# A change to a kernel

A Trainium2 kernel in raw Bass. Each change is traced through the code before it is run; then its result is given, and at the end why.

## The inputs

From the reference program:

~~~python
D_MODEL = 1024
BATCH = 1
SEQ = 256
DEPTH = 1
N_MEM = 256
SSD_EXPAND = 2
D_INNER = SSD_EXPAND * D_MODEL
SSD_HEAD_DIM = 64
SSD_HEADS = D_INNER // SSD_HEAD_DIM
SSD_GROUPS = 4
SSD_STATE = 128
CONV_WIDTH = 4
SSD_CHUNK = 128
XBC_DIM = D_INNER + 2 * SSD_GROUPS * SSD_STATE
MLA_HEADS = 16
QK_NOPE_DIM = 64
QK_ROPE_DIM = 32
QK_HEAD_DIM = QK_NOPE_DIM + QK_ROPE_DIM
V_HEAD_DIM = 64
Q_LORA_RANK = 384
KV_LORA_RANK = 256
ROPE_THETA = 10000.0
Q_BLOCK = 128
XA_HEADS = 4
XA_HEAD_DIM = D_MODEL // XA_HEADS
N_EXPERT_GROUPS = 4
EXPERTS_PER_GROUP = 8
N_EXPERTS = N_EXPERT_GROUPS * EXPERTS_PER_GROUP
TOP_K = 2
D_EXPERT = 256
RMS_EPS = 1e-6
IN_SPLITS = (D_INNER, XBC_DIM, SSD_HEADS, Q_LORA_RANK, KV_LORA_RANK, QK_ROPE_DIM, D_MODEL, D_MODEL)
IN_PROJ_DIM = D_INNER + XBC_DIM + SSD_HEADS + Q_LORA_RANK + KV_LORA_RANK + QK_ROPE_DIM + 2 * D_MODEL
PLE_DIM = 256
MIX_WIDTH = D_MODEL
HG_WIDTH = D_MODEL // 2
HG_HEADS = 4
HG_DK = HG_WIDTH // HG_HEADS
HG_CHUNK = 64
def setup_inputs(seed=0):
    out = dict(first_inputs(seed))
    for name, value in second_inputs(seed + 1).items():
        if name != "x":
            out[name + "_2"] = value
    return out
def setup_inputs(seed=0):
    import zlib
    import numpy as np
    out = dict(_drawn_inputs(seed))
    spreads = {}
    factors = {'ssd_norm': 3.183,
     'q_a_norm': 8.0,
     'kv_a_norm': 4.364,
     'norm_xattn': 5.792,
     'norm_mem': 3.575,
     'b_router_group': 22.523,
     'b_router_expert': 25.839,
     'hg_out_norm_2': 2.814,
     'norm_moe': 6.75,
     'sb_out_norm_2': 2.807}
    for name, (base, spread) in spreads.items():
        noise = np.random.default_rng([zlib.crc32(name.encode()), seed]).standard_normal(out[name].shape)
        drawn = base * np.exp(spread * noise) if base else spread * noise
        out[name] = jnp.asarray(drawn.astype(out[name].dtype))
    for name, factor in factors.items():
        out[name] = (out[name] * factor).astype(out[name].dtype)
    return out
~~~

## The kernel

This version passes the check below. Parts that the changes do not touch are left out, as marked.

~~~python
import numpy as np
import concourse.bass as bass
from concourse import mybir
F32 = mybir.dt.float32
F32R = mybir.dt.float32r
I32 = mybir.dt.int32
U8 = mybir.dt.uint8
ALU = mybir.AluOpType
ACT = mybir.ActivationFunctionType
AX = mybir.AxisListType
KB = 1024
NEG = -1.0e30
EPS = 1e-6
NRAW = 4
NSPL = 3
PIECE = 2048
def flat(x):
    if x is None:
        return []
    if isinstance(x, list):
        return [t for y in x for t in flat(y)]
    return [x]
class Prog:
    ENGINES = ("pe", "act", "dve", "pool", "sp")
    def __init__(self):
        self.q = {e: [] for e in self.ENGINES}
        self.held = {e: [] for e in self.ENGINES}
        self.count = {}
    def put(self, e, fn, after, chain=True):
        waits = flat(after) + self.held[e]
        self.held[e] = []
        if chain and e in ("act", "dve", "pool") and self.q[e]:
            waits.append((e, len(self.q[e]) - 1))
        self.q[e].append((fn, waits, None))
        return e, len(self.q[e]) - 1
    def dma(self, out, in_, sem, after=None, eng="sp"):
        waits = flat(after) + self.held[eng]
        self.held[eng] = []
        self.count[sem] = self.count.get(sem, 0) + 16
        self.q[eng].append((lambda e: e.dma_start(out, in_), waits, sem))
        return "dma", sem, self.count[sem]
    def last(self):
        return [(e, len(self.q[e]) - 1) for e in ("pe", "act", "dve", "pool") if self.q[e]]
    def barrier(self):
        for e in ("pe", "act", "dve", "pool"):
            self.held[e] += [t for t in self.last() if t[0] != e]
    def act(self, out, in_, func, after=None, chain=True, **kw):
        return self.put("act", lambda e: e.activation(out, in_, func, **kw), after, chain)
    def tt(self, out, a, b, op, after=None, chain=True):
        return self.put("dve", lambda e: e.tensor_tensor(out, a, b, op), after, chain)
    def ts(self, out, a, s1, s2, op0, op1=None, after=None):
        if op1 is None:
            return self.put("dve", lambda e: e.tensor_scalar(out, a, s1, None, op0), after)
        return self.put("dve", lambda e: e.tensor_scalar(out, a, s1, s2, op0, op1), after)
    def stt(self, out, a, s, b, op0, op1, after=None):
        return self.put("dve", lambda e: e.scalar_tensor_tensor(out=out, in0=a, scalar=s, in1=b, op0=op0, op1=op1), after)
    def red(self, out, a, op, after=None):
        return self.put("dve", lambda e: e.tensor_reduce(out, a, AX.X, op), after)
    def copy(self, out, a, after=None):
        return self.put("dve", lambda e: e.tensor_copy(out, a), after)
    def mm(self, out, lhsT, rhs, start=True, stop=True, after=None, loose=False):
        return self.put("pe", lambda e: e.matmul(out, lhsT, rhs, start=start, stop=stop, skip_group_check=loose), after)
    def tr(self, out, in_, ident, after=None):
        return self.put("pe", lambda e: e.transpose(out, in_, ident), after)
    def emit(self, nc, sems):
        need = {e: set() for e in self.ENGINES}
        plans = {}
        for e in self.ENGINES:
            seen, plan = {}, []
            for fn, waits, sem in self.q[e]:
                best = {}
                for t in waits:
                    key, n = (t[0], t[1]) if t[0] != "dma" else (("dma", t[1]), t[2])
                    if key == e and e in ("pe", "sp"):
                        continue
                    if n == "all":
                        n = self.count[t[1]]
                    best[key] = max(best.get(key, -1), n)
                todo = []
                for key, n in best.items():
                    if seen.get(key, -1) < n:
                        seen[key] = n
                        todo.append((key, n))
                        if isinstance(key, str):
                            need[key].add(n)
                plan.append((fn, todo, sem))
            plans[e] = plan
        value = {}
        for e in self.ENGINES:
            n, value[e] = 0, {}
            for i in sorted(need[e]):
                n += 1
                value[e][i] = n
        def run(e, eng):
            for i, (fn, todo, sem) in enumerate(plans[e]):
                for key, n in todo:
                    if isinstance(key, str):
                        eng.wait_ge(sems[key], value[key][n])
                    else:
                        eng.wait_ge(sems[key[1]], n)
                ins = fn(eng)
                if sem is not None:
                    ins.then_inc(sems[sem], 16)
                elif i in need[e]:
                    ins.then_inc(sems[e], 1)
        return run
class Weights:
    def __init__(self, P, raw, hi, lo, seq):
        self.P, self.raw, self.hi, self.lo, self.seq = P, raw, hi, lo, seq
        self.rec = []
        self.nload = self.nsplit = self.i = 0
        self.split_tok, self.load_tok, self.free_tok = {}, {}, {}
    def _load(self, j):
        views, n = self.seq[j][:2]
        s = j % NRAW
        tok = None
        for off, a, b, v in views:
            dst = self.raw[s][:, off:off + a * b].rearrange("p (a b) -> p a b", a=a) if len(views) == 1 else None
            if dst is None:
                tot = sum(x[2] for x in views)
                dst = self.raw[s][:, 0:a * tot].rearrange("p (a b) -> p a b", a=a)[:, :, off:off + b]
            tok = self.P.dma(dst, v, f"w{s}", after=self.split_tok.get(j - NRAW))
        self.load_tok[j] = tok
    def _split(self, j):
        n, maps = self.seq[j][1:]
        s, d = j % NRAW, j % NSPL
        raw, hi, lo = self.raw[s], self.hi[d], self.lo[d]
        for dst, src in maps or [(lambda x: x[:, 0:n], lambda x: x[:, 0:n])]:
            t = self.P.act(dst(hi), src(raw), ACT.Copy, after=[self.load_tok[j], self.free_tok.get(j - NSPL)], chain=False)
            self.split_tok[j] = self.P.tt(dst(lo), src(raw), dst(hi).bitcast(F32), ALU.subtract,
                                          after=[t, self.load_tok[j], self.free_tok.get(j - NSPL)], chain=False)
    def ahead(self):
        while self.nsplit < len(self.seq) and self.nsplit <= self.i + 2 and \
                (self.nsplit < NSPL or self.nsplit - NSPL in self.free_tok):
            while self.nload < len(self.seq) and self.nload <= self.nsplit:
                self._load(self.nload)
                self.nload += 1
            self._split(self.nsplit)
            self.nsplit += 1
        while self.nload < len(self.seq) and self.nload - NRAW < self.nsplit:
            self._load(self.nload)
            self.nload += 1
    def next(self, views, maps=None, out=None):
        kt, cols = views[0][1], sum(v[2] for v in views)
        n = kt * cols
        assert n <= PIECE
        self.rec.append((views, n, maps))
        if self.seq is None:
            i = self.i
            self.i += 1
            self.free_tok[i] = None
            d = 0
            tok = None
        else:
            i = self.i
            self.ahead()
            self.i += 1
            d = i % NSPL
            tok = self.split_tok[i]
        n = out or n
        assert n <= PIECE
        h = self.hi[d][:, 0:n].rearrange("p (a b) -> p a b", a=kt)
        l = self.lo[d][:, 0:n].rearrange("p (a b) -> p a b", a=kt)
        return h, l, tok, i
    def free(self, i, tok):
        self.free_tok[i] = tok
class Banks:
    def __init__(self, P, banks):
        self.P, self.banks, self.i = P, banks, 0
        self.tok = [None] * len(banks)
    def get(self, among=None):
        among = among or range(len(self.banks))
        among = list(among)
        b = among[self.i % len(among)]
        self.i += 1
        t, self.tok[b] = self.tok[b], None
        return b, self.banks[b], t
    def free(self, b, tok):
        self.tok[b] = flat(tok)
NCONST = 8
def constants():
    p = np.arange(128)
    ident = np.eye(128, dtype=np.float32)
# ... lines 184 to 186 left out
    tri = (p[:, None] >= p[None, :]).astype(np.float32)
# ... lines 188 to 197 left out
    cst = np.concatenate([ident, qk, sl, st, tri, perm, extra], axis=1)
    masks = np.zeros((128, 7, 128), np.float32)
    for i in range(7):
        L = 2 << i
        same = (p[:, None] // L) == (p[None, :] // L)
        masks[:, i, :] = same & ((p[:, None] % L) < L // 2) & ((p[None, :] % L) >= L // 2)
    reset = np.tile((np.arange(1024) % 64 != 0).astype(np.float32)[None, :], (128, 1))
    return {"c_mat": cst, "c_masks": masks.reshape(128, 7 * 128), "c_reset": reset}
def program(nc, I, out, P, mem, seq, taps=None):
    sb = mem["sb"]
    W = Weights(P, mem["raw"], mem["hi"], mem["lo"], seq)
    B = Banks(P, mem["ps"])
    def tap(name, ap, after):
        if taps is not None:
            t = P.dma(taps[name], ap, "taps", after=after)
            for e in ("pe", "act", "dve"):
                P.held[e].append(t)
    def kp(v, kt):
        return v.rearrange("(k p) n -> p k n", p=128)
    XUh, XUl, H, T8, T8b = mem["XUh"], mem["XUl"], mem["H"], mem["T8"], mem["T8b"]
    cst, ones = mem["cst"], mem["ones"]
    ident = cst[:, 0:128]
    n_qk, n_sl, n_st, tri, perm = (cst[:, 128 * i:128 * (i + 1)] for i in range(1, 6))
    invf, iota = cst[:, 768:769], cst[:, 776:808]
    masks = mem["masks"]
    vec = mem["vec"]
    small = mem["small"]
    R = mem["R"]
# ... lines 226 to 270 left out
    for j in range(2):
        t_dsk = P.copy(dsk[64 * j:64 * j + 64, :],
                       d32[64 * j:64 * j + 64, :].rearrange("p (i two) -> p two i", two=2)[:, j, :], after=[t_c])
    def split(h, l, src, after):
        t = P.act(h, src, ACT.Copy, after=after)
        return P.tt(l, src, h.bitcast(F32), ALU.subtract, after=[t] + flat(after))
    def rstd(src, nt, D, after):
        sq = T8[:, 0:nt, :]
        t = P.act(sq, src[:, 0:nt, :], ACT.Square, after=after)
        b, ps, tf = B.get()
        for k in range(nt):
            tm = P.mm(ps[:, 0:256], ones[:, :], sq[:, k, :], k == 0, k == nt - 1, after=[t, tf, t_ones])
        r = mem["rs"]
        t = P.act(r[:, 0, :], ps[:, 0:256], ACT.Ln, after=[tm, t_eps], scale=1.0 / D, bias=epsc)
        B.free(b, t)
        t = P.act(r[:, 1, :], r[:, 0, :], ACT.Exp, scale=-0.5)
        return r[:, 1, :], t
    def norm(src, nt, D, gain, dst, after):
        r, t = rstd(src, nt, D, after)
        for k in range(nt):
            t2 = P.stt(dst[:, k, :], src[:, k, :], gain[:, k:k + 1], r, ALU.mult, ALU.mult, after=[t, after])
        return t2
    def norm_split(src, nt, D, gain, h, l, after):
        t = norm(src, nt, D, gain, T8b, after)
        return split(h, l, T8b[:, 0:nt, :], [t])
    def triple(ps, h, l, xh, xl, kt, first, last, after, k0=0, loose=False, hl=None):
        for k in range(kt):
            st, sp = first and k == 0, last and k == kt - 1
            P.mm(ps, h(k), xh(k), st, False, after=after, loose=loose)
            P.mm(ps, h(k), xl(k), False, False, loose=loose)
            t = P.mm(ps, l(k), xh(k), False, sp, loose=loose)
        return t
    def linear(w, c0, ncol, xh, xl, kt, ready, evac, k_cols=256):
        for c in range(c0, c0 + ncol, k_cols):
            h, l, tw, i = W.next([(0, kt, k_cols, kp(w, kt)[:, :, c:c + k_cols])])
            b, ps, tf = B.get()
            nt = k_cols // 128
            for j in range(nt):
                t = triple(ps[:, 256 * j:256 * j + 256], lambda k: h[:, k, 128 * j:128 * j + 128],
                           lambda k: l[:, k, 128 * j:128 * j + 128], lambda k: xh[:, k, :], lambda k: xl[:, k, :],
                           kt, True, True, [tw, tf, ready])
            W.free(i, t)
            B.free(b, evac((c - c0) // 128, nt, ps[:, 0:256 * nt].rearrange("p (t n) -> p t n", t=nt), t))
    def linear_tok(w, c0, ncol, xh, xl, kt, ready, evac):
        for c in range(c0, c0 + ncol, 256):
            h, l, tw, i = W.next([(0, kt, 256, kp(w, kt)[:, :, c:c + 256])])
            b, ps, tf = B.get()
            for j in range(2):
                t = triple(ps[:, 256 * j:256 * j + 256], lambda k: xh[:, k, 128 * j:128 * j + 128],
                           lambda k: xl[:, k, 128 * j:128 * j + 128], lambda k: h[:, k, :], lambda k: l[:, k, :],
                           kt, True, True, [tw, tf, ready])
            W.free(i, t)
            B.free(b, evac(c - c0, ps[:, :].rearrange("p (t n) -> p t n", t=2), t))
    def transposes(dst, srcs, after):
        toks = []
        for g in range(0, len(srcs), 4):
            b, ps, tf = B.get()
            n = min(4, len(srcs) - g)
            for j in range(n):
                t = P.tr(ps[:, 128 * j:128 * j + 128], srcs[g + j], ident, after=[after, tf, t_c])
            t = P.copy(dst(g, n), ps[:, 0:128 * n].rearrange("p (a n) -> p a n", a=n), after=[t])
            B.free(b, t)
            toks.append(t)
        return toks[-1]
    b, ps, tf = B.get()
# ... lines 336 to 339 left out
    toks = []
    for d0 in range(0, 8, 2):
        b, ps, tf = B.get()
# ... lines 343 to 347 left out
    t_h = t
# ... lines 349 to 354 left out
    TWO = 2.0 * np.pi
# ... lines 356 to 359 left out
    MAGIC = 12582912.0
# ... lines 361 to 379 left out
    h, l, tw, i = W.next([(0, 8, 32, kp(w_in, 8)[:, :, 5120:5152])], rep4, 1024)
    b, ps, tf = B.get()
# ... lines 382 to 396 left out
    b, ps, tf = B.get()
# ... lines 398 to 406 left out
    def ev_lora(f, n, ps, t, base):
        for j in range(n):
            d, k = dest[base + j]
            t = P.copy(d[:, k, :], ps[:, j, :], after=[t])
        return t
    linear(w_in, 5152, 512, xh, xl, 8, t_u, lambda f, n, ps, t: ev_lora(f, n, ps, t, f))
    b, ps, tf = B.get()
    for j, (c, n, m) in enumerate(((5664, 128, None), (5792, 32, rep4))):
        h, l, tw, i = W.next([(0, 8, n, kp(w_in, 8)[:, :, c:c + n])], m, 1024)
# ... lines 416 to 423 left out
    BT, CT = R("BT", [128, 4, 256], F32, 0), R("CT", [128, 4, 256], F32, 4 * KB)
# ... lines 425 to 430 left out
    acc_tok = [None] * 4
    def ev_conv(ch, n, ps, t, put):
        toks = []
        for j in range(n):
# ... lines 435 to 457 left out
    b, ps, tf = B.get()
# ... lines 459 to 472 left out
    M = R("M", [128, 2, 8, 128], F32, 64 * KB)
    CE = R("CE", [128, 8, 128], F32, 72 * KB)
# ... lines 475 to 497 left out
        b, ps, tf = B.get()
# ... lines 499 to 510 left out
        b, ps, tf = B.get()
# ... lines 512 to 529 left out
    def ev_z(f, n, ps, t):
        s = (f // 2) % 2
        t = P.act(sz[:, 2 * s:2 * s + n, :], ps, ACT.Silu, after=[t, zt[s]])
        zt[s] = P.tt(xs[:, f:f + n, :], xs[:, f:f + n, :], sz[:, 2 * s:2 * s + n, :], ALU.mult, after=[t])
        return t
    zt = [t_y, t_y]
    linear(w_in, 0, 2048, xh, xl, 8, t_u, ev_z)
    t_z = zt[1]
# ... lines 538 to 542 left out
    G = R("G", [128, 8, 256], F32, 0)
    t_g = [None]
    def ev_gate(f, n, ps, t):
        t_g[0] = P.act(G[:, f:f + n, :], ps, ACT.Sigmoid, after=[t])
        return t_g[0]
    linear(w_in, 5824, 1024, xh, xl, 8, t_u, ev_gate)
    def ev_ssd(f, n, ps, t):
        t_g[0] = P.tt(G[:, f:f + n, :], G[:, f:f + n, :], ps, ALU.mult, after=[t, t_g0])
        return t_g[0]
# ... lines 552 to 571 left out
        h, l, tw, i = W.next([(0, 3, 384, kp(wq, 3)[:, :, 384 * q:384 * q + 384])], qmap)
        h, l = (x.rearrange("p a b -> p (a b)") for x in (h, l))
        b, ps, tf = B.get()
# ... lines 575 to 577 left out
        t2 = P.act(qn[:, 2 * q:2 * q + 2, :], ps[:, :].rearrange("p (a n) -> p a n", a=2), ACT.Copy, after=[t])
        B.free(b, t2)
        b, ps, tf = B.get()
# ... lines 581 to 588 left out
        h, l, tw, i = W.next([(0, 2, 1024, kp(wkv, 2)[:, :, 1024 * q:1024 * q + 1024])], kvmap)
# ... lines 590 to 610 left out
        b, ps, tf = B.get()
# ... lines 612 to 627 left out
    SC = 96.0 ** -0.5
# ... lines 629 to 643 left out
        ta = P.stt(Pm0[:, :, :], p0[:, :].rearrange("p (a n) -> p a n", a=4), SC, nqk4, ALU.mult, ALU.add, after=[t0, t_ptr])
# ... lines 645 to 672 left out
        b, ps, tf = B.get()
# ... lines 674 to 684 left out
    def ev_gate2(f, n, ps, t):
        t_g[0] = P.act(G2[:, f:f + n, :], ps, ACT.Sigmoid, after=[t])
        return t_g[0]
# ... lines 688 to 690 left out
    def ev_mla(f, n, ps, t):
        t = P.tt(G2[:, f:f + n, :], G2[:, f:f + n, :], ps, ALU.mult, after=[t, t_g0])
        P.tt(G[:, f:f + n, :], G[:, f:f + n, :], G2[:, f:f + n, :], ALU.add, after=[t_gs])
        t_g[0] = t_mx[0] = split(MXh[:, f:f + n, :], MXl[:, f:f + n, :], G[:, f:f + n, :], P.last())
        return t
    t_mx = [None]
    linear(I["w_mla_out"][0], 0, 1024, OAh, OAl, 8, t_oa, ev_mla)
    def ev_res(f, n, ps, t):
        t_g[0] = P.tt(H[:, f:f + n, :], H[:, f:f + n, :], ps, ALU.add, after=[t])
        return t_g[0]
    linear(I["w_o"][0], 0, 1024, MXh, MXl, 8, t_mx[0], ev_res)
    t_h = t_g[0]
# ... lines 703 to 707 left out
        b, ps, tf = B.get()
# ... lines 709 to 719 left out
    def ev_to(dst):
        def ev(f, n, ps, t):
            t_g[0] = P.act(dst[:, f:f + n, :], ps, ACT.Copy, after=[t])
            return t_g[0]
        return ev
    def ev_tok(dst):
        def ev(c, ps, t):
            t_g[0] = P.act(dst[:, :, c:c + 256], ps, ACT.Copy, after=[t])
            return t_g[0]
        return ev
# ... lines 730 to 734 left out
    PXT = [R(f"PXT{j}", [128, 4, 256], F32, (24 + 4 * j) * KB) for j in range(2)]
    OXh, OXl = R("OXh", [128, 8, 256], F32R, 0), R("OXl", [128, 8, 256], F32R, 8 * KB)
    toks = []
# ... lines 738 to 762 left out
        b, ps, tf = B.get()
# ... lines 764 to 770 left out
    t_h = t_g[0]
    tap("h2", H[:, :, :], t_h)
    P.barrier()
    t_xt = norm_split(H, 8, 1024, col["norm_moe"], XUh[:, :, :], XUl[:, :, :], [t_h])
    CBt = R("CBt", [128, 32, 256], F32, 0)
    lg = R("lg", [128, 2, 40], F32, 32 * KB)
    rt = R("rt", [128, 256], F32, 33 * KB)
    comb = R("comb", [128, 2, 128], F32, 34 * KB)
    combT = R("combT", [128, 256], F32, 35 * KB)
    h, l, tw, i = W.next([(0, 8, 4, kp(I["w_router_group"][0], 8)), (4, 8, 32, kp(I["w_router_expert"][0], 8))])
    b, ps, tf = B.get()
# ... lines 782 to 789 left out
    def first_of(dst, v, mx, n, s):
        P.ts(dst, v, mx, None, ALU.is_equal)
        P.ts(s, dst, -1000.0, 1000.0, ALU.mult, ALU.add)
        P.tt(s, s, iota[:, 0:n], ALU.add)
        P.red(rt[:, 255:256], s, ALU.min)
        return P.ts(dst, iota[:, 0:n], rt[:, 255:256], None, ALU.is_equal)
    tzc = P.put("dve", lambda e: e.memset(comb[:, :, :], 0.0), None)
    for j in range(2):
        gl, el = lg[:, j, 0:4], lg[:, j, 4:36]
        gm, ng, gs, gw = (rt[:, i:i + 1] for i in range(0, 4))
        og, s4, e4 = rt[:, 8:12], rt[:, 12:16], rt[:, 16:20]
        ein, o1, o2, s8, ea = rt[:, 24:32], rt[:, 32:40], rt[:, 40:48], rt[:, 48:56], rt[:, 56:64]
        m1, m2, dl, w2, w1, dn = (rt[:, i:i + 1] for i in range(64, 70))
        big = rt[:, 96:128].rearrange("p (g e) -> p g e", g=4)
        P.red(gm, gl, ALU.max)
# ... lines 805 to 817 left out
        first_of(o2, ea, m2, 8, s8)
        t = P.tt(dl, m2, m1, ALU.subtract)
        t = P.act(w2, dl, ACT.Exp, after=[t])
        P.ts(dn, w2, 1.0, None, ALU.add, after=[t])
        P.put("dve", lambda e, w1=w1, dn=dn: e.reciprocal(w1, dn), None)
        P.tt(w1, w1, gw, ALU.mult)
        P.tt(w2, w2, w1, ALU.mult)
        P.ts(o1, o1, w1, None, ALU.mult)
        P.stt(o1, o2, w2, o1, ALU.mult, ALU.add)
        t = P.tt(comb[:, j, 0:32].rearrange("p (g e) -> p g e", g=4), o1.unsqueeze(1).broadcast_to([128, 4, 8]),
                 og.unsqueeze(2).broadcast_to([128, 4, 8]), ALU.mult)
    b, ps, tf = B.get()
    for j in range(2):
        t2 = P.tr(ps[:, 128 * j:128 * j + 128], comb[:, j, :], ident, after=[t, tf])
    t = P.copy(combT[:, :], ps[:, 0:256], after=[t2])
    B.free(b, t)
    tap("combT", combT[0:32, :], t)
    for q in range(16):
        b, ps, tf = B.get()
        for j in range(2):
            e = 2 * q + j
            t2 = P.mm(ps[:, 256 * j:256 * j + 256], ident[0:32, e:e + 1].broadcast_to([32, 128]), combT[0:32, :], after=[t, tf])
        t_cb = P.act(CBt[:, 2 * q:2 * q + 2, :], ps[:, :].rearrange("p (a n) -> p a n", a=2), ACT.Copy, after=[t2])
        B.free(b, t_cb)
    def gated(pfx, steps, xh, xl, ready):
        hs = [R(f"{pfx}hs{j}", [128, 2, 256], F32, (40 + 2 * j) * KB) for j in range(2)]
        ah = [R(f"{pfx}ah{j}", [128, 2, 256], F32R, (44 + 2 * j) * KB) for j in range(2)]
        al = [R(f"{pfx}al{j}", [128, 2, 256], F32R, (48 + 2 * j) * KB) for j in range(2)]
        ybanks = [B.banks[4 + j] for j in range(4)]
        yfree = flat([B.tok[4 + j] for j in range(4)])
        n = len(steps)
        used = [None, None]
        def up(e):
            g, u, _, scale, ts = steps[e]
            res = []
            for w in (g, u):
                h, l, tw, i = W.next([(0, 8, 256, kp(w, 8))])
                b, ps, tf = B.get(range(4))
                for j in range(2):
                    t = triple(ps[:, 256 * j:256 * j + 256], lambda k: h[:, k, 128 * j:128 * j + 128],
                               lambda k: l[:, k, 128 * j:128 * j + 128], lambda k: xh[:, k, :], lambda k: xl[:, k, :],
                               8, True, True, [tw, tf, ready])
                W.free(i, t)
                res.append((b, ps[:, :].rearrange("p (a n) -> p a n", a=2), t))
            s = e % 2
            (bg, pg, tg), (bu, pu, tu) = res
            t = P.act(hs[s][:, :, :], pg, ACT.Silu, after=[tg, used[s]])
            B.free(bg, t)
            t = P.tt(hs[s][:, :, :], hs[s][:, :, :], pu, ALU.mult, after=[t, tu])
            B.free(bu, t)
            if scale is not None:
                t = P.tt(hs[s][:, :, :], hs[s][:, :, :], scale.unsqueeze(1).broadcast_to([128, 2, 256]), ALU.mult, after=[ts])
            return split(ah[s][:, :, :], al[s][:, :, :], hs[s][:, :, :], [t, used[s]])
        def down(e, ta):
            h, l, tw, i = W.next([(0, 2, 1024, kp(steps[e][2], 2))])
            s = e % 2
            for d in range(8):
                ps = ybanks[d // 2][:, 256 * (d % 2):256 * (d % 2) + 256]
                for k in range(2):
                    st, sp = e == 0 and k == 0 and d % 2 == 0, e == n - 1 and k == 1
                    c = slice(128 * d, 128 * d + 128)
                    P.mm(ps, h[:, k, c], ah[s][:, k, :], st, False, after=[tw, ta, yfree], loose=True)
                    P.mm(ps, h[:, k, c], al[s][:, k, :], False, False, loose=True)
                    t = P.mm(ps, l[:, k, c], ah[s][:, k, :], False, sp, loose=True)
            W.free(i, t)
            used[s] = t
            return t
        ta = up(0)
        for e in range(n):
            tb = up(e + 1) if e + 1 < n else None
            t = down(e, ta)
            ta = tb
        return [y[:, :].rearrange("p (a n) -> p a n", a=2) for y in ybanks], t
    wg, wu, wd = I["w_exp_gate"][0], I["w_exp_up"][0], I["w_exp_down"][0]
    ys, t = gated("moe", [(wg[e], wu[e], wd[e], CBt[:, e, :], t_cb) for e in range(32)], XUh, XUl, t_xt)
    for j in range(4):
        t_h = P.tt(H[:, 2 * j:2 * j + 2, :], H[:, 2 * j:2 * j + 2, :], ys[j], ALU.add, after=[t])
        B.free(4 + j, t_h)
    t_h = norm(H, 8, 1024, col["norm_final"], H, [t_h])
    tap("h3", H[:, :, :], t_h)
    P.barrier()
    reset = R("reset", [128, 1024], F32, 70 * KB)
    t_reset = P.dma(reset[:, :], I["c_reset"], "reset", after=P.last())
    t_u2 = norm_split(H, 8, 1024, col["attn_pre_norm_2"], XUh[:, :, :], XUl[:, :, :], [t_h])
    w2 = I["w_in_2"][0]
    hq, hz = R("hq", [128, 4, 256], F32, 0), R("hz", [128, 4, 256], F32, 4 * KB)
# ... lines 904 to 906 left out
    def ev_f(dst, func):
        def ev(f, n, ps, t):
            t_g[0] = P.act(dst[:, f:f + n, :], ps, func, after=[t])
            return t_g[0]
        return ev
# ... lines 912 to 939 left out
    P.stt(a(e2), a(hz), 0.0, a(e1), ALU.min, ALU.subtract, after=[t])
# ... lines 941 to 948 left out
    P.tt(a(e3), a(e3), a(e2), ALU.add, after=[t])
# ... lines 950 to 958 left out
        b, ps, tf = B.get()
# ... lines 960 to 964 left out
    for lv in range(8):
        L = 2 << lv
        m = L // 2
        X = Xs[lv % 2]
# ... lines 969 to 1014 left out
        b, ps, tf = B.get()
# ... lines 1016 to 1028 left out
    Z = R("Z", [128, 4, 384], F32, 36 * KB)
# ... lines 1030 to 1055 left out
        b, ps, tf = B.get()
# ... lines 1057 to 1068 left out
    def post(src, gain, after):
        t = norm(src, 8, 1024, gain, T8b, after)
        return P.tt(H[:, :, :], H[:, :, :], T8b[:, :, :], ALU.add)
    t_h = post(mx, col["attn_post_norm_2"], [t_g[0]])
# ... lines 1073 to 1079 left out
    ys, t = gated("ffn", [(wgu[:, 256 * c:256 * c + 256], wgu[:, 2816 + 256 * c:2816 + 256 * c + 256],
                           wdn[256 * c:256 * c + 256, :], None, None) for c in range(11)], XUh, XUl, t_u3)
    ff = R("ff", [128, 8, 256], F32, 52 * KB)
    for j in range(4):
        t2 = P.copy(ff[:, 2 * j:2 * j + 2, :], ys[j], after=[t])
        B.free(4 + j, t2)
    t_h = post(ff, col["ffn_post_norm_2"], [t2])
    tap("h5", H[:, :, :], t_h)
    t_p = P.dma(pin[:, :, :], I["p_2"][0, 0].rearrange("(t p) d -> p t d", p=128), "p", after=[t_u3])
    b, ps, tf = B.get()
# ... lines 1090 to 1095 left out
    pg = R("pg", [128, 8, 256], F32, 60 * KB)
    linear(I["ple_gate_2"][0], 0, 1024, XUh, XUl, 8, t_hx, ev_f(pg, ACT.Sigmoid))
    t_pg = t_g[0]
    def ev_ple(f, n, ps, t):
        t = P.tt(pg[:, f:f + n, :], pg[:, f:f + n, :], ps, ALU.mult, after=[t, t_pg])
        t_g[0] = P.tt(H[:, f:f + n, :], H[:, f:f + n, :], pg[:, f:f + n, :], ALU.add, after=[t_h])
        return t
    linear(I["ple_proj_2"][0], 0, 1024, PTh, PTl, 2, t_pt, ev_ple, k_cols=256)
    t_h = t_g[0]
    ot = R("ot", [128, 2, 1024], F32, 68 * KB)
    for j in range(2):
        for q in range(2):
            b, ps, tf = B.get()
            for r in range(4):
                t = P.tr(ps[:, 128 * r:128 * r + 128], H[:, 4 * q + r, 128 * j:128 * j + 128], ident, after=[t_h, tf])
            t = P.copy(ot[:, j, 512 * q:512 * q + 512], ps[:, :], after=[t])
            B.free(b, t)
        P.dma(out[0, 128 * j:128 * j + 128, :], ot[:, j, :], "out", after=[t])
    return W.rec
def build(nc, I, out, taps=None):
    base = (nc.sbuf_base + 63) // 64 * 64
    at = [base]
    used = set()
    def sb(name, shape, dt, offset=None):
        n = 1
        for s in shape[1:]:
            n *= s
        n *= 1 if dt == U8 else 4
        if offset is None:
            offset = at[0]
            at[0] += (n + 63) // 64 * 64
        return nc.alloc_sbuf_tensor_at(name, shape, dt, offset=offset)
    mem = {"sb": sb}
# ... lines 1129 to 1131 left out
    mem["XUh"], mem["XUl"] = sb("XUh", [128, 8, 256], F32R), sb("XUl", [128, 8, 256], F32R)
    mem["H"] = sb("H", [128, 8, 256], F32)
    mem["T8"] = sb("T8", [128, 8, 256], F32)
    mem["T8b"] = sb("T8b", [128, 8, 256], F32)
    mem["cst"] = sb("cst", [128, 896], F32)
    mem["ones"] = sb("ones", [128, 128], F32)
    mem["masks"] = sb("masks", [128, 896], U8)
    mem["vec"] = sb("vec", [128, 256], F32)
    mem["small"] = sb("small", [128, 64], F32)
    mem["brt"] = sb("brt", [128, 36], F32)
    mem["rs"] = sb("rs", [128, 2, 256], F32)
    mem["cs"] = sb("cs", [128, 2, 256], F32)
    mem["sm"] = sb("sm", [128, 128], F32)
    mem["lb"] = sb("lb", [128, 32], F32)
    top = nc.sbuf_usable_end // 64 * 64
    rbase = at[0]
    size = top - rbase
    made = {}
    def R(name, shape, dt, offset):
        if name not in made:
            n = 4
            for s in shape[1:]:
                n *= s
            assert offset + n <= size, (name, offset + n, size)
            made[name] = sb(name, shape, dt, rbase + offset)
        return made[name]
    mem["R"] = R
    mem["posi"] = R("posi", [128, 256], I32, 18 * KB)
    mem["ps"] = [nc.alloc_psum_tensor(f"ps{i}", [128, 512], F32) for i in range(8)]
    rec = program(nc, I, out, Prog(), mem, None, taps)
    P = Prog()
    program(nc, I, out, P, mem, rec, taps)
    sems = {n: nc.alloc_semaphore(f"s_{n}") for n in list(Prog.ENGINES) + sorted(P.count)}
    run = P.emit(nc, sems)
    with nc.Block() as block:
        @block.tensor
        def _(e):
            run("pe", e)
        @block.scalar
        def _(e):
            run("act", e)
        @block.vector
        def _(e):
            run("dve", e)
        @block.gpsimd
        def _(e):
            run("pool", e)
        @block.sync
        def _(e):
            run("sp", e)
            for n in ("out", "taps"):
                if n in P.count:
                    e.wait_ge(sems[n], P.count[n])
def kernel(**inputs):
    import concourse.bacc as bacc
    from concourse.bass_utils import run_bass_kernel_spmd
    nc = bacc.Bacc("TRN2", target_bir_lowering=False, num_devices=1)
    arrays = {f"in_{k}": np.ascontiguousarray(v) for k, v in inputs.items()}
    arrays.update({f"in_{k}": v for k, v in constants().items()})
    aps = {k[3:]: nc.dram_tensor(k, a.shape, mybir.dt.from_np(a.dtype), kind="ExternalInput").ap() for k, a in arrays.items()}
    out = nc.dram_tensor("out_0", (1, 256, 1024), F32, kind="ExternalOutput").ap()
    build(nc, aps, out)
    r = run_bass_kernel_spmd(nc, [arrays], core_ids=[0])
    return r.results[0]["out_0"]
~~~

## The check

Each version is built for the chip and then run in the instruction-level simulator with its race detector on. The run must end, and the outputs must be finite and agree with the reference within bounds. A version can fail by a data race, a semaphore race, a deadlock, NaN or inf, wrong values, a read of memory that it has not written, or a refusal by the build. The simulator fills memory that was never written with NaN and refuses most reads of bytes that still belong to an earlier tile. The race detector takes semaphore waits and drains, with what follows from them, as order. Queue order serves between TensorE's matmuls and transposes, except in the row-tile case below; on another engine it does not order a compute instruction's write after an earlier compute instruction's read, whatever the distance. It also counts as data races, when nothing orders them, two engines on one PSUM bank and 32-partition quadrant, reads included; two matmuls from different row tiles of one tiling mode into one bank and quadrant; and two Pool instructions in which different Q7 cores both read or both write the same 16 partitions, the cores being counted from each operand's start partition. A wait on an engine's compute instruction covers its earlier compute instructions. Most reads of SBUF or PSUM bytes last written under another tensor's name are refused, padding included.

## Change 1, to the kernel above

~~~diff
--- before.py
+++ after.py
@@ -14,6 +14,7 @@
 NRAW = 4
 NSPL = 3
 PIECE = 2048
+CAP = 64
 def flat(x):
     if x is None:
         return []
@@ -22,7 +23,8 @@
     return [x]
 class Prog:
     ENGINES = ("pe", "act", "dve", "pool", "sp")
-    def __init__(self):
+    def __init__(self, part):
+        self.part = part
         self.q = {e: [] for e in self.ENGINES}
         self.held = {e: [] for e in self.ENGINES}
         self.count = {}
@@ -30,9 +32,9 @@
         waits = flat(after) + self.held[e]
         self.held[e] = []
         if chain and e in ("act", "dve", "pool") and self.q[e]:
-            waits.append((e, len(self.q[e]) - 1))
+            waits.append((e, len(self.q[e]) - 1, self.part))
         self.q[e].append((fn, waits, None))
-        return e, len(self.q[e]) - 1
+        return e, len(self.q[e]) - 1, self.part
     def dma(self, out, in_, sem, after=None, eng="sp"):
         waits = flat(after) + self.held[eng]
         self.held[eng] = []
@@ -40,7 +42,7 @@
         self.q[eng].append((lambda e: e.dma_start(out, in_), waits, sem))
         return "dma", sem, self.count[sem]
     def last(self):
-        return [(e, len(self.q[e]) - 1) for e in ("pe", "act", "dve", "pool") if self.q[e]]
+        return [(e, len(self.q[e]) - 1, self.part) for e in ("pe", "act", "dve", "pool") if self.q[e]]
     def barrier(self):
         for e in ("pe", "act", "dve", "pool"):
             self.held[e] += [t for t in self.last() if t[0] != e]
@@ -70,6 +72,8 @@
             for fn, waits, sem in self.q[e]:
                 best = {}
                 for t in waits:
+                    if t[0] != "dma" and t[2] != self.part:
+                        continue
                     key, n = (t[0], t[1]) if t[0] != "dma" else (("dma", t[1]), t[2])
                     if key == e and e in ("pe", "sp"):
                         continue
@@ -85,6 +89,8 @@
                             need[key].add(n)
                 plan.append((fn, todo, sem))
             plans[e] = plan
+        for e, n, _ in self.last():
+            need[e].add(n)
         value = {}
         for e in self.ENGINES:
             n, value[e] = 0, {}
@@ -95,20 +101,23 @@
             for i, (fn, todo, sem) in enumerate(plans[e]):
                 for key, n in todo:
                     if isinstance(key, str):
-                        eng.wait_ge(sems[key], value[key][n])
+                        eng.wait_ge(sems[key + self.part], value[key][n])
                     else:
                         eng.wait_ge(sems[key[1]], n)
                 ins = fn(eng)
                 if sem is not None:
                     ins.then_inc(sems[sem], 16)
                 elif i in need[e]:
-                    ins.then_inc(sems[e], 1)
+                    ins.then_inc(sems[e + self.part], 1)
+            for key, n, _ in self.last():
+                eng.wait_ge(sems[key + self.part], value[key][n])
         return run
 class Weights:
     def __init__(self, P, raw, hi, lo, seq):
         self.P, self.raw, self.hi, self.lo, self.seq = P, raw, hi, lo, seq
         self.rec = []
         self.nload = self.nsplit = self.i = 0
+        self.limit = len(seq) if seq is not None else 0
         self.split_tok, self.load_tok, self.free_tok = {}, {}, {}
     def _load(self, j):
         views, n = self.seq[j][:2]
@@ -130,7 +139,7 @@
             self.split_tok[j] = self.P.tt(dst(lo), src(raw), dst(hi).bitcast(F32), ALU.subtract,
                                           after=[t, self.load_tok[j], self.free_tok.get(j - NSPL)], chain=False)
     def ahead(self):
-        while self.nsplit < len(self.seq) and self.nsplit <= self.i + 2 and \
+        while self.nsplit < self.limit and self.nsplit <= self.i + 2 and \
                 (self.nsplit < NSPL or self.nsplit - NSPL in self.free_tok):
             while self.nload < len(self.seq) and self.nload <= self.nsplit:
                 self._load(self.nload)
@@ -164,6 +173,14 @@
         return h, l, tok, i
     def free(self, i, tok):
         self.free_tok[i] = tok
+    def state(self):
+        return self.nload, self.nsplit, self.i, dict(self.load_tok)
+    def enter(self, P, state, limit):
+        self.P, self.limit = P, limit
+        self.nload, self.nsplit, self.i, load = state
+        self.load_tok = dict(load)
+        self.split_tok = {j: None for j in range(self.nsplit)}
+        self.free_tok = {j: None for j in range(self.i)}
 class Banks:
     def __init__(self, P, banks):
         self.P, self.banks, self.i = P, banks, 0
@@ -202,11 +219,22 @@
         same = (p[:, None] // L) == (p[None, :] // L)
         masks[:, i, :] = same & ((p[:, None] % L) < L // 2) & ((p[None, :] % L) >= L // 2)
     reset = np.tile((np.arange(1024) % 64 != 0).astype(np.float32)[None, :], (128, 1))
-    return {"c_mat": cst, "c_masks": masks.reshape(128, 7 * 128), "c_reset": reset}
-def program(nc, I, out, P, mem, seq, taps=None):
-    sb = mem["sb"]
+    slots = np.concatenate([np.tile(np.arange(256, dtype=np.float32)[None, :], (128, 1)),
+                            (128 * np.arange(16)[None, :] + p[:, None]).astype(np.float32)], axis=1)
+    return {"c_slots": slots, "c_mat": cst, "c_masks": masks.reshape(128, 7 * 128), "c_reset": reset}
+def program(nc, I, out, parts, mem, seq, bounds, taps=None):
+    P = parts["start"]
     W = Weights(P, mem["raw"], mem["hi"], mem["lo"], seq)
+    W.limit = bounds[0]
     B = Banks(P, mem["ps"])
+    ends = []
+    def enter(name, state, limit, count):
+        nonlocal P
+        P = parts[name]
+        P.count = dict(count)
+        W.enter(P, state, limit)
+        B.P = P
+        B.tok = [None] * len(B.banks)
     def tap(name, ap, after):
         if taps is not None:
             t = P.dma(taps[name], ap, "taps", after=after)
@@ -793,7 +821,16 @@
         P.tt(s, s, iota[:, 0:n], ALU.add)
         P.red(rt[:, 255:256], s, ALU.min)
         return P.ts(dst, iota[:, 0:n], rt[:, 255:256], None, ALU.is_equal)
-    tzc = P.put("dve", lambda e: e.memset(comb[:, :, :], 0.0), None)
+    slots = R("slots", [128, 272], F32, 38 * KB)
+    flag = R("flag", [128, 4], I32, 39 * KB + 512)
+    posrow = R("posrow", [128, 2, 256], F32, 36 * KB)
+    ohs = R("ohs", [128, 2, 2, 32], F32, 0)
+    sel = R("sel", [128, 2, 32], F32, 1 * KB)
+    strict = R("strict", [128, 128], F32, 2 * KB)
+    rk = R("rk", [128, 2, 64], F32, 3 * KB)
+    t_slots = P.dma(slots[:, :], I["c_slots"], "slots", after=P.last())
+    P.put("dve", lambda e: e.memset(comb[:, :, :], 0.0), None)
+    P.tt(strict[:, :], ones[:, :], tri, ALU.subtract)
     for j in range(2):
         gl, el = lg[:, j, 0:4], lg[:, j, 4:36]
         gm, ng, gs, gw = (rt[:, i:i + 1] for i in range(0, 4))
@@ -822,23 +859,37 @@
         P.put("dve", lambda e, w1=w1, dn=dn: e.reciprocal(w1, dn), None)
         P.tt(w1, w1, gw, ALU.mult)
         P.tt(w2, w2, w1, ALU.mult)
-        P.ts(o1, o1, w1, None, ALU.mult)
-        P.stt(o1, o2, w2, o1, ALU.mult, ALU.add)
-        t = P.tt(comb[:, j, 0:32].rearrange("p (g e) -> p g e", g=4), o1.unsqueeze(1).broadcast_to([128, 4, 8]),
+        for k, o in enumerate((o1, o2)):
+            P.tt(ohs[:, j, k, :].rearrange("p (g e) -> p g e", g=4), o.unsqueeze(1).broadcast_to([128, 4, 8]),
                  og.unsqueeze(2).broadcast_to([128, 4, 8]), ALU.mult)
+        P.ts(comb[:, j, 0:32], ohs[:, j, 0, :], w1, None, ALU.mult)
+        P.stt(comb[:, j, 0:32], ohs[:, j, 1, :], w2, comb[:, j, 0:32], ALU.mult, ALU.add)
+        t = P.tt(sel[:, j, :], ohs[:, j, 0, :], ohs[:, j, 1, :], ALU.add)
+    b, ps, tf = B.get()
+    P.mm(ps[:, 0:32], strict[:, :], sel[:, 0, :], after=[t, tf])
+    P.mm(ps[:, 64:96], ones[:, :], sel[:, 0, :], True, False)
+    P.mm(ps[:, 64:96], strict[:, :], sel[:, 1, :], False, True)
+    P.mm(ps[:, 128:160], ones[:, :], sel[:, 0, :], True, False)
+    t = P.mm(ps[:, 128:160], ones[:, :], sel[:, 1, :], False, True)
+    P.red(rt[:, 70:71], ps[:, 128:160], ALU.max, after=[t])
+    P.copy(flag[:, 0:1], rt[:, 70:71])
+    for j in range(2):
+        t = P.stt(rk[:, j, 0:32], iota, 64.0, ps[:, 64 * j:64 * j + 32], ALU.mult, ALU.add)
+        for k in range(2):
+            P.tt(rk[:, j, 32:64], ohs[:, j, k, :], rk[:, j, 0:32], ALU.mult)
+            t = P.red(comb[:, j, 32 + k:33 + k], rk[:, j, 32:64], ALU.add)
+    B.free(b, t)
     b, ps, tf = B.get()
     for j in range(2):
         t2 = P.tr(ps[:, 128 * j:128 * j + 128], comb[:, j, :], ident, after=[t, tf])
     t = P.copy(combT[:, :], ps[:, 0:256], after=[t2])
     B.free(b, t)
     tap("combT", combT[0:32, :], t)
-    for q in range(16):
-        b, ps, tf = B.get()
-        for j in range(2):
-            e = 2 * q + j
-            t2 = P.mm(ps[:, 256 * j:256 * j + 256], ident[0:32, e:e + 1].broadcast_to([32, 128]), combT[0:32, :], after=[t, tf])
-        t_cb = P.act(CBt[:, 2 * q:2 * q + 2, :], ps[:, :].rearrange("p (a n) -> p a n", a=2), ACT.Copy, after=[t2])
-        B.free(b, t_cb)
+    b, ps, tf = B.get()
+    for k in range(2):
+        t2 = P.mm(ps[:, 256 * k:256 * k + 256], ident[0:64, 32 + k:33 + k].broadcast_to([64, 128]), combT[0:64, :], after=[t, tf])
+    t = P.copy(posrow[:, :, :], ps[:, :].rearrange("p (a n) -> p a n", a=2), after=[t2])
+    B.free(b, t)
     def gated(pfx, steps, xh, xl, ready):
         hs = [R(f"{pfx}hs{j}", [128, 2, 256], F32, (40 + 2 * j) * KB) for j in range(2)]
         ah = [R(f"{pfx}ah{j}", [128, 2, 256], F32R, (44 + 2 * j) * KB) for j in range(2)]
@@ -889,10 +940,164 @@
             ta = tb
         return [y[:, :].rearrange("p (a n) -> p a n", a=2) for y in ybanks], t
     wg, wu, wd = I["w_exp_gate"][0], I["w_exp_up"][0], I["w_exp_down"][0]
-    ys, t = gated("moe", [(wg[e], wu[e], wd[e], CBt[:, e, :], t_cb) for e in range(32)], XUh, XUl, t_xt)
-    for j in range(4):
-        t_h = P.tt(H[:, 2 * j:2 * j + 2, :], H[:, 2 * j:2 * j + 2, :], ys[j], ALU.add, after=[t])
-        B.free(4 + j, t_h)
+    def add_y(ys, t):
+        for j in range(4):
+            P.tt(H[:, 2 * j:2 * j + 2, :], H[:, 2 * j:2 * j + 2, :], ys[j], ALU.add, after=[t])
+    def dense():
+        for q in range(16):
+            b, ps, tf = B.get()
+            for j in range(2):
+                e = 2 * q + j
+                t2 = P.mm(ps[:, 256 * j:256 * j + 256], ident[0:32, e:e + 1].broadcast_to([32, 128]), combT[0:32, :], after=[t, tf])
+            t_cb = P.act(CBt[:, 2 * q:2 * q + 2, :], ps[:, :].rearrange("p (a n) -> p a n", a=2), ACT.Copy, after=[t2])
+            B.free(b, t_cb)
+        add_y(*gated("moe", [(wg[e], wu[e], wd[e], CBt[:, e, :], t_cb) for e in range(32)], XUh, XUl, None))
+    def sparse():
+        XTh, XTl = R("XTh", [128, 2, 1024], F32R, 0), R("XTl", [128, 2, 1024], F32R, 8 * KB)
+        Pg = [R(f"Pg{i}", [128, 2, 256], F32R, (16 + 2 * i) * KB) for i in range(2)]
+        PT = [R(f"PT_{i}", [128, 256], F32R, (20 + i) * KB) for i in range(2)]
+        ah = [R(f"spah{i}", [128, 2, 128], F32R, (22 + i) * KB) for i in range(4)]
+        al = [R(f"spal{i}", [128, 2, 128], F32R, (26 + i) * KB) for i in range(4)]
+        hs = [R(f"sphs{i}", [128, 2, 64], F32, 30 * KB + 512 * i) for i in range(2)]
+        pg = R("pgrp", [128, 8, 2, 2], F32, 31 * KB)
+        wsl = R("wsl", [128, 16], F32, 31 * KB + 512)
+        eq = [R(f"speq{i}", [128, 256], F32, (32 + i) * KB) for i in range(2)]
+        Xgh = [R(f"Xgh{i}", [128, 8, 256], F32R, (40 + 16 * i) * KB) for i in range(2)]
+        Xgl = [R(f"Xgl{i}", [128, 8, 256], F32R, (48 + 16 * i) * KB) for i in range(2)]
+        Yh = [XUh[:, 4 * i:4 * i + 4, :].rearrange("p a n -> p (a n)") for i in range(2)]
+        Yl = [XUl[:, 4 * i:4 * i + 4, :].rearrange("p a n -> p (a n)") for i in range(2)]
+        iota256, sid = slots[:, 0:256], slots[:, 256:272]
+        ybanks = [B.banks[4 + j] for j in range(4)]
+        dbanks = [B.banks[2], B.banks[3]]
+        for i in range(4):
+            o = 64 * (1 - i % 2)
+            for x in (ah[i], al[i]):
+                t_z = P.ts(x[:, :, o:o + 64], ones[:, 0:128].rearrange("p (a n) -> p a n", a=2), 0.0, None, ALU.mult,
+                           after=[t_slots])
+        for g in range(8):
+            t_pg = P.ts(pg[:, g, :, :], comb[:, :, 32:34], -256.0 * g, None, ALU.add)
+        for j in range(2):
+            for q in range(2):
+                b, ps, tf = B.get(range(4))
+                for r in range(4):
+                    t = P.tr(ps[:, 128 * r:128 * r + 128], T8b[:, 4 * q + r, 128 * j:128 * j + 128], ident, after=[tf])
+                c = slice(512 * q, 512 * q + 512)
+                t_xt = split(XTh[:, j, c], XTl[:, j, c], ps[:, :], [t])
+                B.free(b, t_xt)
+        used = [None] * 4
+        ready = {}
+        def gather(g):
+            s = g % 2
+            for j in range(2):
+                P.ts(eq[j][:, :], iota256, pg[:, g, j, 0:1], None, ALU.is_equal)
+                t = P.stt(Pg[s][:, j, :], iota256, pg[:, g, j, 1:2], eq[j][:, :], ALU.is_equal, ALU.add, after=used)
+            b, ps, tf = B.get(range(2))
+            for r in range(2):
+                for j in range(2):
+                    t2 = P.mm(ps[:, 2 * r:2 * r + 2], Pg[s][:, j, 128 * r:128 * r + 128].bitcast(F32),
+                              comb[:, j, 4 * g + 2 * r:4 * g + 2 * r + 2], j == 0, j == 1, after=[t, tf])
+            for r in range(2):
+                for o in range(2):
+                    p = slice(64 * o, 64 * o + 64)
+                    t3 = P.act(wsl[p, 2 * g + r:2 * g + r + 1], ps[p, 2 * r + o:2 * r + o + 1], ACT.Copy, after=[t2])
+            B.free(b, t3)
+            toks = [t3]
+            for x, X, eng in ((XTh, Xgh, "act"), (XTl, Xgl, "dve")):
+                for q in range(4):
+                    b, ps, tf = B.get(range(2))
+                    for r in range(2):
+                        for j in range(2):
+                            k = 2 * q + r
+                            t2 = P.mm(ps[:, 256 * r:256 * r + 256], x[:, j, 128 * k:128 * k + 128], Pg[s][:, j, :],
+                                      j == 0, j == 1, after=[t, tf, t_xt])
+                    v = ps[:, :].rearrange("p (a n) -> p a n", a=2)
+                    if eng == "act":
+                        t3 = P.act(X[s][:, 2 * q:2 * q + 2, :], v, ACT.Copy, after=[t2])
+                    else:
+                        t3 = P.copy(X[s][:, 2 * q:2 * q + 2, :], v, after=[t2])
+                    B.free(b, t3)
+                toks.append(t3)
+            ready[g] = toks
+        def up(e):
+            g, s = e // 4, (e // 4) % 2
+            c = slice(64 * (e % 4), 64 * (e % 4) + 64)
+            b, ps, tf = B.get(range(2))
+            for n, w in enumerate((wg[e], wu[e])):
+                h, l, tw, i = W.next([(0, 8, 256, kp(w, 8))])
+                for j in range(2):
+                    m = 2 * n + j
+                    t = triple(ps[:, 64 * m:64 * m + 64], lambda k: h[:, k, 128 * j:128 * j + 128],
+                               lambda k: l[:, k, 128 * j:128 * j + 128], lambda k: Xgh[s][:, k, c], lambda k: Xgl[s][:, k, c],
+                               8, True, True, [tw, tf, ready[g]])
+                W.free(i, t)
+            v = ps[:, 0:256].rearrange("p (a n) -> p a n", a=4)
+            x, u = hs[e % 2], e % 4
+            o = slice(64 * (e % 2), 64 * (e % 2) + 64)
+            t = P.act(x[:, :, :], v[:, 0:2, :], ACT.Silu, after=[t])
+            t = P.tt(x[:, :, :], x[:, :, :], v[:, 2:4, :], ALU.mult, after=[t])
+            B.free(b, t)
+            return split(ah[u][:, :, o], al[u][:, :, o], x[:, :, :], [t, used[u]])
+        def down(e, ta):
+            h, l, tw, i = W.next([(0, 2, 1024, kp(wd[e], 2))])
+            u, odd = e % 4, e % 2 == 1
+            for f in range(2):
+                c = slice(512 * f, 512 * f + 512)
+                for k in range(2):
+                    P.mm(dbanks[f][:, :], ah[u][:, k, :], h[:, k, c], not odd and k == 0, False,
+                         after=[tw, ta, t_z, None if odd else B.tok[2:4]])
+                    P.mm(dbanks[f][:, :], al[u][:, k, :], h[:, k, c], False, False)
+                    t = P.mm(dbanks[f][:, :], ah[u][:, k, :], l[:, k, c], False, odd and k == 1)
+            W.free(i, t)
+            used[u] = t
+            return t
+        back = [None, None]
+        def leave(p, t):
+            s, w = p % 2, wsl[:, p:p + 1]
+            P.ts(eq[0][:, :], posrow[:, 0, :], sid[:, p:p + 1], None, ALU.is_equal)
+            P.stt(PT[s][:, :], posrow[:, 1, :], sid[:, p:p + 1], eq[0][:, :], ALU.is_equal, ALU.add, after=[back[s]])
+            for f in range(2):
+                c = slice(512 * f, 512 * f + 512)
+                ta = P.act(Yh[s][:, c], dbanks[f][:, :], ACT.Copy, after=[t, back[s]], scale=w)
+                td = P.stt(Yl[s][:, c], dbanks[f][:, :], w, Yh[s][:, c].bitcast(F32), ALU.mult, ALU.subtract, after=[ta])
+                B.tok[2 + f] = [td]
+            return td
+        def scatter(p, t):
+            s = p % 2
+            for d in range(8):
+                ps = ybanks[d // 2][:, 256 * (d % 2):256 * (d % 2) + 256]
+                c = slice(128 * d, 128 * d + 128)
+                P.mm(ps, Yh[s][:, c], PT[s][:, :], p == 0 and d % 2 == 0, False, after=[t], loose=True)
+                t2 = P.mm(ps, Yl[s][:, c], PT[s][:, :], False, p == 15, loose=True)
+            back[s] = t2
+            return t2
+        gather(0)
+        ta, late = up(0), None
+        for e in range(32):
+            if e % 4 == 1 and e < 28:
+                gather(e // 4 + 1)
+            tb = up(e + 1) if e < 31 else None
+            if late:
+                scatter(*late)
+                late = None
+            t = down(e, ta)
+            ta = tb
+            if e % 2 == 1:
+                late = (e // 2, leave(e // 2, t))
+        t = scatter(*late)
+        add_y([y[:, :].rearrange("p (a n) -> p a n", a=2) for y in ybanks], t)
+    state, count = W.state(), P.count
+    ends.append(W.i)
+    enter("sparse", state, bounds[1], count)
+    sparse()
+    after_sparse, n_sparse = W.state(), dict(P.count)
+    if seq is None:
+        W.rec = W.rec[:state[2]]
+    enter("dense", state, bounds[1], count)
+    dense()
+    ends.append(W.i)
+    assert W.state()[:3] == after_sparse[:3] and P.count == n_sparse
+    enter("end", W.state(), bounds[2], P.count)
+    t_h = None
     t_h = norm(H, 8, 1024, col["norm_final"], H, [t_h])
     tap("h3", H[:, :, :], t_h)
     P.barrier()
@@ -1111,7 +1316,7 @@
             t = P.copy(ot[:, j, 512 * q:512 * q + 512], ps[:, :], after=[t])
             B.free(b, t)
         P.dma(out[0, 128 * j:128 * j + 128, :], ot[:, j, :], "out", after=[t])
-    return W.rec
+    return W.rec, ends + [W.i]
 def build(nc, I, out, taps=None):
     base = (nc.sbuf_base + 63) // 64 * 64
     at = [base]
@@ -1158,11 +1363,22 @@
     mem["R"] = R
     mem["posi"] = R("posi", [128, 256], I32, 18 * KB)
     mem["ps"] = [nc.alloc_psum_tensor(f"ps{i}", [128, 512], F32) for i in range(8)]
-    rec = program(nc, I, out, Prog(), mem, None, taps)
-    P = Prog()
-    program(nc, I, out, P, mem, rec, taps)
-    sems = {n: nc.alloc_semaphore(f"s_{n}") for n in list(Prog.ENGINES) + sorted(P.count)}
-    run = P.emit(nc, sems)
+    names = ("start", "sparse", "dense", "end")
+    rec, bounds = program(nc, I, out, {n: Prog(n) for n in names}, mem, None, (0, 0, 0), taps)
+    parts = {n: Prog(n) for n in names}
+    program(nc, I, out, parts, mem, rec, bounds, taps)
+    total = parts["end"].count
+    sems = {n: nc.alloc_semaphore(f"s_{n}") for n in [e + n for n in names for e in Prog.ENGINES[:4]] + sorted(total)}
+    runs = {n: p.emit(nc, sems) for n, p in parts.items()}
+    flag = mem["R"]("flag", [128, 4], I32, 39 * KB + 512)
+    def run(name, e):
+        runs["start"](name, e)
+        most = e.value_load(flag[0:1, 0:1])
+        with e.If(most > CAP):
+            runs["dense"](name, e)
+        with e.If(most <= CAP):
+            runs["sparse"](name, e)
+        runs["end"](name, e)
     with nc.Block() as block:
         @block.tensor
         def _(e):
@@ -1180,8 +1396,8 @@
         def _(e):
             run("sp", e)
             for n in ("out", "taps"):
-                if n in P.count:
-                    e.wait_ge(sems[n], P.count[n])
+                if n in total:
+                    e.wait_ge(sems[n], total[n])
 def kernel(**inputs):
     import concourse.bacc as bacc
     from concourse.bass_utils import run_bass_kernel_spmd
~~~

### Trace

1. Hunks, in order.
   - `CAP = 64`; `Prog` takes a part name, and engine tokens become triples.
   - `emit` drops tokens of other parts, uses semaphores `e+part`, and ends each part with waits on every engine's last instruction.
   - `Weights` gains `limit`, `state`, `enter`; a constant `c_slots` [128,272] is added.
   - `program` takes four parts.
   - The router gains `slots` (38 KB), `flag` (39.5 KB), `posrow` (36 KB), `ohs`, `sel`, `strict`, `rk` (0 to 3.5 KB).
   - `dense()` holds the old experts; `sparse()` gathers 64 slots per expert.
   - `build` makes 16 engine semaphores, has each engine load `flag`, and branches.

2. Do parts lose a wait? `if t[0] != "dma" and t[2] != self.part: continue` drops old engine tokens. In exchange `for key, n, _ in self.last(): eng.wait_ge(...)` stands at every part's end on all five queues, and `need[e].add(n)` makes those indices increment. Of the engine semaphores, an untaken branch touches only its own. Engine ordering closes; DMA tokens are kept but not joined at a part's end.

3. Weights. At the end of start, `limit = bounds[0]` gives nsplit = i, and loads run at most four ahead. Sparse asks for gate, up, gate, up, down in the same sequence as dense (`up(0)`, `up(1)`, `down(0)`), so the prefetched views agree. `W.rec[:state[2]]` removes the duplicate record. Load j waits on split j-4, which lies in the same part or before its fence. `assert W.state()[:3] == after_sparse[:3]` holds: both branches end with nsplit = limit.

4. Router arithmetic. `strict` = 1 - (p >= q) = (p < q), so `mm(strict, sel)` gives an exclusive rank; token half 1 adds all of half 0. Position = 64e + rank, at most 2047, put in comb columns 32 and 33. Groups in one bank finish before the next start flag, as the zero-region rule needs. `combT[0:64]` times ident column 32+k yields `posrow`; comb was memset whole, so nothing unwritten enters. `flag` holds the largest count.

5. Sparse space: XT 0-16, Pg 16-20, PT 20-22, ah/al 22-30, hs 30-31, pgrp 31, wsl 31.5, eq 32-34 (over `lg` and `rt`, both finished), comb 34, combT 35, posrow 36, slots 38-39.06, flag 39.5, Xg 40-72 KB. No live overlap. `eq`, `XTh` and the others are written under their names before a read. The zero halves of ah/al are written before `t_z`, for which PE waits.

6. Gather. Group 0: Pg[0] is filled, then matmuls in banks 0 and 1. Group 2, at e=5, rewrites Pg[0] after `used`, whose newest entry is down(4), later on PE than gather(0); matmuls complete in program order. Xgh[0] is rewritten only after a PE matmul queued behind up(3). Last: gather(7) at e=25, before up(28). Columns 4g+2r and +1 go to partitions 0-63 and 64-127 of `wsl`, matching expert parity.

7. Up and down. Could hs[e%2] be overwritten by ACT while DVE reads it for split(e-2)? down(e-2) waits on that split and precedes up(e) on PE; up's token carries it. ah[e%4] waits `used[u]`. Banks 2 and 3: an even expert starts with `B.tok[2:4]`, an odd one accumulates and stops; `leave` has ACT read, then DVE after `ta`, then sets the tokens. At e=0 those tokens come from the transposes' splits. Every pair of reads of one bank is ordered.

8. Scatter. p=0 starts on even d, and odd d overwrites through the cleared bits of the same bank; p=15 stops. Yh, Yl and PT wait on `back[s]`. The final `scatter(*late)` follows expert 31. Unused slots give zero rows with zero weight. Values agree with the dense sum.

9. DMA `slots`. Sparse waits through `after=[t_slots]` on the zeroing, then DVE's chain carries it. Dense never waits on it, and the end part writes `Z` at 36 to 42 KB, over 38 KB. On the dense branch no printed wait names that DMA: the fences cover engines. Which branch the inputs take cannot be computed from the printed lines; the average count is 16, so sparse is likely.

10. `flag` readers. `most = e.value_load(flag[0:1, 0:1])` runs on all five queues after start's fence, so the writer is ordered. Who overwrites those bytes? `Z = R("Z", [128, 4, 384], F32, 36 * KB)` covers 36 to 42 KB, hence 39.5 KB, in the end part. PE, ACT and DVE put increments after their loads, and the branch's end waits carry these to the others. SP issues later weight DMAs whose semaphores are waited on.

11. Pool remains. Its queue runs `run("pool", e)`; no printed line puts anything on Pool, so `last()` omits it and no fence waits for it. After its load Pool only waits and never increments. The write of `Z` on another engine therefore has no wait following from Pool's read, on either branch. Engines synchronise only through semaphores, as the Trainium skill says in its architecture page, so elapsed time is no order. A Pool instruction in left-out lines could supply one, and whether a register load counts as an access is not printed.

12. Builder questions. Matmuls with 64 and 512 moving columns fit a bank. ACT `Copy` with a [128,1] scale is a form ScalarE takes. fp32 to int32 for `flag` is an ordinary conversion. No refusal is evident.

13. Weighing. The arithmetic, slots and banks of sparse hold. One unordered overlap remains against `Z`: Pool's read of `flag` on both branches. The forecast is a data race, with moderate confidence because the treatment of register loads and the omitted lines could close it.

Verdict before the run: it fails with a data race (chance of passing: 47 in 100).

### Result

The version failed with a data race.

~~~text
RaceCondition: Single-core race (core 0)
WRITE(he2_181) without proper synchronization with prior op READ(flag_135) which is Pool_sequencer instruction #20, but this WRITE is only synchronized with Pool_sequencer instructions through #17.
Prior Instruction I-22378 :  PL TensorLoad wait:S[s_poolstart]>=6 out=[R[Pool_tmp_load_flag_135_22377]] in=[dt.int32@flag_135_set:[[4, 1], [1, 1]]] 
Current Instruction I-21748 : DVE TensorTensor wait:S[s_dveend]>=41 out=[dt.float32@he2_181_set:[[1024, 128], [1, 1024]]] in=[dt.float32@he1_180_set:[[1024, 128], [1, 1024]], dt.float32@lb_73_set+24:[[32, 128], [1, 4], [0, 256]]] op=AluOpType.max  update:S[s_dveend]++1
~~~

## Trying a fix

Step 11 found it: Pool's TensorLoad of flag_135, #20, follows the last Pool instruction any wait covers, #17, so DVE's he2_181 write is unordered. Bytes no later tensor reuses cure every queue's load. Step 9's `slots` DMA has no wait of its own on dense; a DVE wait gives it one.

~~~diff
--- before.py
+++ after.py
@@ -823,5 +823,5 @@
         return P.ts(dst, iota[:, 0:n], rt[:, 255:256], None, ALU.is_equal)
     slots = R("slots", [128, 272], F32, 38 * KB)
-    flag = R("flag", [128, 4], I32, 39 * KB + 512)
+    flag = mem["flag"]
     posrow = R("posrow", [128, 2, 256], F32, 36 * KB)
     ohs = R("ohs", [128, 2, 2, 32], F32, 0)
@@ -830,5 +830,5 @@
     rk = R("rk", [128, 2, 64], F32, 3 * KB)
     t_slots = P.dma(slots[:, :], I["c_slots"], "slots", after=P.last())
-    P.put("dve", lambda e: e.memset(comb[:, :, :], 0.0), None)
+    P.put("dve", lambda e: e.memset(comb[:, :, :], 0.0), t_slots)
     P.tt(strict[:, :], ones[:, :], tri, ALU.subtract)
     for j in range(2):
@@ -1345,4 +1345,5 @@
     mem["small"] = sb("small", [128, 64], F32)
     mem["brt"] = sb("brt", [128, 36], F32)
+    mem["flag"] = sb("flag", [128, 4], I32, at[0] - 32)
     mem["rs"] = sb("rs", [128, 2, 256], F32)
     mem["cs"] = sb("cs", [128, 2, 256], F32)
@@ -1371,5 +1372,5 @@
     sems = {n: nc.alloc_semaphore(f"s_{n}") for n in [e + n for n in names for e in Prog.ENGINES[:4]] + sorted(total)}
     runs = {n: p.emit(nc, sems) for n, p in parts.items()}
-    flag = mem["R"]("flag", [128, 4], I32, 39 * KB + 512)
+    flag = mem["flag"]
     def run(name, e):
         runs["start"](name, e)
~~~

brt fills 144 of its 192 reserved bytes; flag takes bytes 160 to 176, so the space total is unchanged and no later tensor lands there. Its loads then have no overwriter. The comb memset's wait orders the slots DMA before both branches through DVE's fence. The remaining risks are the allocator's treatment of the tail of brt and a fault later in the end part that this race hid. Chance of passing: 84 in 100.

The patched version passed the check.

The run confirms that moving `flag` into the tail of `brt` removes the reported race; it was not run on a chip. That is a cure: no printed line rewrites those bytes. The wait on `t_slots` was not tested alone, so it is not proven; it orders the `slots` DMA on both branches, but gives up that DMA's overlap with the router's work on DVE. A wait at the start of `dense()` would also do.

## Why change 1 failed

The rule comes from the message: a sequencer's register load is a read that a later write must be ordered after. Before the change `flag` did not exist.

The Trainium skill's architecture overview says engines synchronise only through semaphores, so the order is missing on a chip as well. Pool would have to lag by a whole branch to load a wrong value. It could then wait on the untaken branch's semaphores. Harm is not settled.

The trace in hindsight. The forecast was right, and steps 10 and 11 decided it: Pool reads `flag` and nothing afterwards orders a later write. The message names `he2`, where the trace had `Z`; `Z` at 36 to 42 KB overlaps too, but is not the reported pair.

Step 11 is false in "so `last()` omits it and no fence waits for it": the load waits for `s_poolstart` at 6, so Pool had work in start and start's fence covers it. That step rested on left-out lines. The conclusion stands, because the load follows that fence.

The doubt whether a register load counts as an access is settled: it does. The `slots` DMA, which step 9 found with no wait of its own on the dense branch, has one in the patched version, on `t_slots`; no run shows a gap there.

To carry over. When a change makes every engine load a branch flag from SBUF, check for each engine which later increment follows its load, and whether those bytes are reused; an engine that only waits afterwards leaves its read unordered.
